# A change to a kernel

A Trainium2 kernel in raw Bass. Each change is traced through the code before it is run; then its result is given, and at the end why.

## The inputs

From the reference program:

~~~python
D_MODEL = 1024
BATCH = 1
SEQ = 512
DEPTH = 1
HEAD_DIM = 64
N_HEADS = 8
N_KV_HEADS = 2
GROUP = N_HEADS // N_KV_HEADS
WINDOW = 128
BLOCK = 128
ATTN_SCALE = HEAD_DIM ** -0.5
ATTN_WIDTH = N_HEADS * HEAD_DIM
KV_WIDTH = N_KV_HEADS * HEAD_DIM
CONV_GROUPS = 8
CONV_WIDTH = CONV_GROUPS * 64
CONV_K = 3
IN_WIDTH = ATTN_WIDTH + 2 * KV_WIDTH + 3 * CONV_WIDTH + 2 * D_MODEL
D_FF = 2816
FFN_CONV_K = 3
NORM_EPS = 1e-5
DEPTH_2 = 2
CHUNK = 64
MIX_WIDTH = D_MODEL
ATT_HEADS = 8
ATT_HEAD_DIM = 64
ATT_WIDTH = ATT_HEADS * ATT_HEAD_DIM
LEFT_CHUNKS = 8
BAND = (LEFT_CHUNKS + 1) * CHUNK
REL_CLIP = 256
RET_HEADS = 4
RET_HEAD_DIM = 128
RET_WIDTH = RET_HEADS * RET_HEAD_DIM
SPLIT_WIDTHS = (ATT_WIDTH, ATT_WIDTH, ATT_WIDTH, ATT_WIDTH,
                RET_WIDTH, RET_WIDTH, RET_WIDTH, RET_WIDTH)
IN_WIDTH_2 = sum(SPLIT_WIDTHS)
EPS = 1e-6
ROPE_BASE = 10000.0
NEG_INF = -1e30
_drawn_inputs = setup_inputs
def setup_inputs(seed=0):
    out = dict(first_inputs(seed))
    for name, value in second_inputs(seed + 1).items():
        if name != "x":
            out[name + "_2"] = value
    return out
def setup_inputs(seed=0):
    import zlib
    import numpy as np
    out = dict(_drawn_inputs(seed))
    spreads = {}
    factors = {'sinks': 7.599, 'ffn_norm': 2.922, 'rel_bias_2': 8.0, 'final_gain_2': 2.867}
    for name, (base, spread) in spreads.items():
        noise = np.random.default_rng([zlib.crc32(name.encode()), seed]).standard_normal(out[name].shape)
        drawn = base * np.exp(spread * noise) if base else spread * noise
        out[name] = __import__('jax').numpy.asarray(drawn.astype(out[name].dtype))
    for name, factor in factors.items():
        out[name] = (out[name] * factor).astype(out[name].dtype)
    return out
~~~

## The kernel

This version passes the check below. Parts that the changes do not touch are left out, as marked.

~~~python
from contextlib import ExitStack
import numpy as np
import concourse.bass as bass
from concourse import mybir
F32 = mybir.dt.float32
F32R = mybir.dt.float32r
I32 = mybir.dt.int32
ALU = mybir.AluOpType
ACT = mybir.ActivationFunctionType
P = 128
SEQ = 512
NB = SEQ // P
D = 1024
KT = D // P
D_FF = 2816
FT = D_FF // P
BAND = 639
MASKED = -1e30
NO_MAX = -3e38
EPS1, EPS2 = 1e-5, 1e-6
RET_HEADS, RET_DIM = 4, 128
IN1, BRANCH, OUT1, UP, DOWN = 0, 34, 42, 50, 94
IN2, OUT2, LAYER_UNITS = 116, 148, 40
# ... lines 24 to 38 left out
        decay = np.exp(np.abs(c - p) * log_g) * RET_DIM ** -0.5
# ... lines 40 to 45 left out
def two_pi_parts(scale):
    rest, parts = 2 * np.pi * scale, []
    for _ in range(5):
        unit = 2.0 ** (np.floor(np.log2(rest)) - 8)
        part = np.floor(rest / unit) * unit
        parts.append(float(part))
        rest -= part
    return parts
# ... lines 54 to 57 left out
):
    constants = nc.inline_tensor(shape_constants(), name="shape_constants")
    constants = constants if isinstance(constants, bass.AP) else constants.ap()
    band_rows = nc.dram_tensor("band_rows", (16, BAND + 1), F32, kind="Internal").ap()
    base = (nc.sbuf_base + 63) // 64 * 64
    K = 1024
    placed = [base]
    def keep(name, shape, dt):
        size = int(np.prod(shape[1:])) * 4
        t = nc.alloc_sbuf_tensor_at(name, shape, dt, offset=placed[0])
        placed[0] += (size + 31) // 32 * 32
        return t
    raw = keep("raw", [P, 2, 8, 256], F32)
    w_hi = keep("w_hi", [P, 4, 8, P], F32R)
    w_lo = keep("w_lo", [P, 4, 8, P], F32R)
    h = keep("h", [P, KT, SEQ], F32)
# ... lines 74 to 81 stand in the diff
    cols = keep("cols", [P, N_COLS], F32)
    taps = keep("taps", [P, 132], F32)
    gg = keep("gg", [P, KT], F32)
    sink_cols = keep("sink_cols", [P, 8], F32)
    consts = keep("consts", [P, 2], F32)
    peak = keep("peak", [P, 2, 2], F32)
    neg_peak = keep("neg_peak", [P, 2, 2], F32)
# ... lines 89 to 95 stand in the diff
        end = region + int(kb * K) + size
        assert end <= 229344, (name, end - 229344)
        return nc.alloc_sbuf_tensor_at(name, shape, dt, offset=region + int(kb * K))
# ... lines 99 to 101 left out
    bias_rows = at("bias_rows", [16, 513], F32, 18)
# ... lines 103 to 131 left out
    v2 = at("v2", [P, NB, SEQ], F32, 20)
    rq = at("rq", [P, 4, SEQ], F32, 28)
    rk = at("rk", [P, 4, SEQ], F32, 36)
# ... lines 135 to 154 stand in the diff
    aux = [nc.alloc_psum_tensor(f"aux{i}", [P, SEQ], F32) for i in range(4)]
    def sem(name):
        return nc.alloc_semaphore(name)
# ... lines 158 to 163 stand in the diff
    out_stored = sem("out_stored")
    hi_ready = sem("hi_ready")
    lo_ready = sem("lo_ready")
    unit_done = sem("unit_done")
# ... lines 168 to 176 left out
    sq_ready = sem("sq_ready")
# ... lines 178 to 184 stand in the diff
    conv_made = sem("conv_made")
# ... lines 186 to 207 left out
    g_ready = sem("g_ready")
# ... lines 209 to 214 left out
    ret_read = sem("ret_read")
# ... lines 216 to 222 stand in the diff
    angle_ready = sem("angle_ready")
    rotary_ready = sem("rotary_ready")
# ... lines 225 to 235 left out
        def then(self, instruction):
            self.n += 1
            instruction.then_inc(self.semaphore, 1)
        def settle(self):
            self.engine.wait_ge(self.semaphore, self.n)
# ... lines 241 to 249 left out
    def _(sp):
# ... lines 251 to 270 left out
        for i in range(11):
# ... lines 272 to 277 left out
            sp.wait_ge(lo_ready, 2 * n - 2)
            for j in range(2):
                dst = raw[:, n % 2, 4 * j:4 * j + 4, :].rearrange("p (k c) n -> p k (c n)", c=2)
                src = pair[j].rearrange("p k c n -> p k (c n)")
                sp.dma_start(dst, src).then_inc(raw_loaded[n % 2], 16)
        for layer in range(LAYERS):
# ... lines 284 to 300 stand in the diff
            sp.wait_ge(out_ready, b + 1)
            sp.dma_start(out[0, b * P:(b + 1) * P, :], out_rows[:, b, :]).then_inc(out_stored, 16)
        sp.wait_ge(out_stored, 16 * NB)
    @block.tensor
    def _(pe):
        def products(u, bank, rows, right_hi, right_lo, first, last, waits=None):
            for j, r in enumerate(rows):
# ... lines 308 to 312 left out
                done = pe.matmul(bank, lo, right_hi[j], start=False, stop=last and j == len(rows) - 1)
# ... lines 314 to 318 left out
        def project(u, phase, order=tuple(range(KT)), middle=None, hi=x_hi, lo=x_lo, ready=x_ready,
                    wait=False):
            operands_wait(u)
            bank = main[u % 4][:]
# ... lines 323 to 325 left out
            for part in range(2):
                some = order[4 * part:4 * part + 4]
                done = products(u, bank, some, [hi[:, k, :] for k in some], [lo[:, k, :] for k in some],
                                part == 0, part == 1, lambda j, part=part: tile_wait(4 * part + j))
# ... lines 330 to 338 stand in the diff
            done.then_inc(v_turned, 1)
        def mix(i, step, blocks, value, turned):
# ... lines 341 to 343 left out
            for half in range(2):
                for j, kb in enumerate(blocks):
                    done = pe.matmul(aux[3][:, half * P:(half + 1) * P], value(kb),
# ... lines 347 to 393 left out
        for u in range(IN1, BRANCH):
# ... lines 395 to 399 left out
            project(u, 0, wait=u == 0, middle=(lambda u=u: slot1(first_slot(u))) if attends else None)
# ... lines 401 to 407 stand in the diff
        for u in range(BRANCH, OUT1):
# ... lines 409 to 415 left out
            products(u, aux[u % 4][:], range(4, 8), [conv_hi[:, k, :] for k in range(4)],
                     [conv_lo[:, k, :] for k in range(4)], True, True).then_inc(unit_done, 1)
        for u in range(OUT1, UP):
            project(u, 0, hi=merged_hi, lo=merged_lo, ready=merged_ready, wait=u == OUT1)
# ... lines 420 to 426 stand in the diff
            for j in (2 * panel, 2 * panel + 1):
                half, k = j // 11, 2 * (j % 11)
                if half == 1 and k == 0 and c == 0:
                    pe.wait_ge(bank_empty, emptied(DOWN - 1))
                pe.wait_ge(g_ready, k + 2)
                for ch in range(2):
                    bank = (main if half else aux)[2 * c + ch][:]
                    done = products(u, bank, [4 * (j % 2) + ch, 4 * (j % 2) + 2 + ch],
# ... lines 435 to 441 left out
        for layer in range(LAYERS):
# ... lines 443 to 445 left out
            def ret_mix(r, layer=layer):
                n = 16 * layer + r
                head, j = divmod(r, NB)
                pe.wait_ge(ret_decayed, n + 1)
                if j == 0:
                    if n:
                        pe.wait_ge(ret_read, 4 * layer + head)
                    pe.wait_ge(v_ready, 1 + 8 * layer + 4 + head + 1)
                pe.matmul(aux[2][:, j * P:SEQ], rv[:, j, head * P:(head + 1) * P],
                          decayed[:, r % 2, 0:SEQ - j * P], start=j == 0, stop=j == NB - 1,
                          skip_group_check=True).then_inc(ret_mixed, 1)
            def ret_slot(r, layer=layer):
# ... lines 458 to 468 stand in the diff
                        pe.wait_ge(ret_decayed, n - 1)
                    if j == 0:
                        pe.wait_ge(rotated, 8 * layer + 4 + head + 1)
                    pe.matmul(aux[r % 2][:, 0:SEQ - j * P], rk[:, head, j * P:(j + 1) * P],
                              rq[:, head, j * P:SEQ], start=True, stop=True).then_inc(ret_scored, 1)
            for i in range(32):
                u = u0 + i
                def slot(s, i=i, layer=layer):
# ... lines 477 to 486 left out
                    if 24 <= s < 42:
# ... lines 488 to 505 stand in the diff
                    turn_out = i - 1
# ... lines 507 to 509 left out
                    for b in range(NB):
                        done = pe.transpose(aux[turn_out % 2][:, b * P:(b + 1) * P],
                                            scaled[:, turn_out % 2, b * P:(b + 1) * P], ident[:])
                    done.then_inc(out_turned, 1)
        pe.wait_ge(scaled_ready, KT)
        pe.wait_ge(out_copied, KT - 2)
# ... lines 516 to 526 stand in the diff
        act.dma_start(x_rows[:], x[0].rearrange("(b p) d -> p b d", p=P)).then_inc(x_loaded, 16)
# ... lines 528 to 536 left out
                      conv_w[0].rearrange("j (t p) -> (j t) p", p=P)).then_inc(vec_loaded, 16)
# ... lines 538 to 544 stand in the diff
            if u >= UNITS:
                return
            n = u // 2
            act.wait_ge(raw_loaded[n % 2], 32 * (n // 2 + 1))
            if u >= 4:
                act.wait_ge(unit_done, u - 3)
            act.activation(w_hi[:, u % 4, :, :], raw[:, n % 2, :, (u % 2) * P:(u % 2 + 1) * P],
                           ACT.Copy).then_inc(hi_ready, 1)
        def input_tile(n, k, gain, two=False):
            act.activation(x_hi[:, k, :], h[:, k, :], ACT.Copy, scale=gain).then_inc(x_hi_ready, 1)
            square(n, k, two)
        def square(n, k, two=False):
            if n >= 1:
                act.wait_ge(sq_added, n)
            if two:
# ... lines 560 to 568 stand in the diff
                negative = neg_peak[:, i % 2, half:half + 1]
                if sink is not None:
                    head = sink + half
# ... lines 572 to 589 left out
        for u in range(4):
            split(u)
        act.wait_ge(cols_ready, 1)
# ... lines 593 to 599 stand in the diff
        def attn_round(t):
            act.wait_ge(mixed_read, 4 * t + 4)
            act.activation(attn_hi[:, t, :], q1[:, t, :], ACT.Copy).then_inc(attn_hi_ready, 1)
# ... lines 603 to 641 left out
        for u in range(BRANCH, OUT1):
            m = u - BRANCH
            for g in range(2):
# ... lines 645 to 647 left out
                done = act.activation(gates[:, tile, :], gates[:, tile, :], ACT.Sigmoid,
                                      bias=cols[:, C_BIN + 18 + tile:C_BIN + 19 + tile])
            done.then_inc(gate_ready, 1)
            act.wait_ge(unit_done, u + 1)
            split(u + 4)
            act.wait_ge(merge_made, m + 1)
            act.activation(merged_hi[:, m, :], gates[:, m, :], ACT.Copy).then_inc(merged_hi_ready, 1)
        for u in range(OUT1, UP):
            m = u - OUT1
            act.wait_ge(unit_done, u + 1)
# ... lines 658 to 669 stand in the diff
            act.activation(target, up_in[:, u % 2, 2:SEQ + 2], ACT.Copy,
                           scale=taps[:, 88 + tile:89 + tile]).then_inc(conv_started, 1)
            act.wait_ge(up_made, u - UP + 1)
            if part < 2:
                act.activation(target, target, ACT.Silu).then_inc(silu_ready, 1)
            else:
# ... lines 676 to 684 stand in the diff
                    n = (0 if panel == 5 else 4) + 2 * c + ch
                    k = DOWN_ORDER[n]
                    act.wait_ge(bank_empty, DOWN + n + 1)
                    input_tile(2 * KT + n, k, gg[:, k:k + 1], two=True)
        blocks2 = lambda s: s % NB + 1
        for layer in range(LAYERS):
            u0 = IN2 + LAYER_UNITS * layer
            def slot2(s, layer=layer):
                attention_slot(s, 16 + 16 * layer, blocks2, soft2, turned2, lambda s: None)
            def ret_norm(head, layer=layer):
                act.wait_ge(ret_read, 4 * layer + head + 1)
                act.activation(squares[:, head % 2, :], rq[:, head, :], ACT.Square)\
# ... lines 697 to 725 stand in the diff
                    target = (v2 if i <= 12 else rv)[:, :, t * P:(t + 1) * P]
                    act.activation(target, aux[3][:].rearrange("p (b d) -> p b d", b=NB), ACT.Copy)\
# ... lines 728 to 748 left out
            for i in range(8):
# ... lines 750 to 756 left out
                else:
                    square(n, i)
                    if i >= 1:
                        act.wait_ge(out_turned, i)
                        act.activation(out_rows[:, :, (i - 1) * P:i * P],
                                       aux[(i - 1) % 2][:].rearrange("p (b d) -> p b d", b=NB), ACT.Copy)\
                            .then_inc(out_copied, 1)
# ... lines 764 to 771 stand in the diff
        def split(u):
            if u >= UNITS:
                return
            n = u // 2
            dve.wait_ge(hi_ready, u + 1)
            if u >= 4:
                dve.wait_ge(unit_done, u - 3)
            dve.tensor_tensor(w_lo[:, u % 4, :, :], raw[:, n % 2, :, (u % 2) * P:(u % 2 + 1) * P],
                              w_hi[:, u % 4, :, :].bitcast(F32), ALU.subtract).then_inc(lo_ready, 1)
        def input_rest(n, k, gain):
# ... lines 782 to 794 stand in the diff
            else:
                dve.scalar_tensor_tensor(target, main[u % 4][:], scale, factor[:], ALU.mult, ALU.mult)\
# ... lines 797 to 835 left out
        for k in range(KT):
# ... lines 837 to 840 left out
            if k >= 1:
                dve.wait_ge(h_ready, k)
# ... lines 843 to 853 stand in the diff
# ... lines 854 to 924 left out
        def add_residual(u, k, bank):
            dve.tensor_tensor(h[:, k, :], bank, h[:, k, :], ALU.add).then_inc(bank_empty, 1)
        for u in range(OUT1, UP):
            m = u - OUT1
            dve.wait_ge(unit_done, u + 1)
            split(u + 4)
            add_residual(u, m, main[u % 4][:])
            if m >= 1:
# ... lines 933 to 939 stand in the diff
            split(u + 4)
            if u == UP:
                dve.wait_ge(factor_ready, 2)
                dve.wait_ge(ident_ready, 3)
            tile = 2 * i + part % 2 + (FT if part >= 2 else 0)
            if u >= UP + 2:
                dve.wait_ge(up_made, u - UP - 1)
            apply_factor(u, up_in[:, u % 2, 2:SEQ + 2])
            target = (gate_y if part < 2 else val_y)[:, part % 2, :]
# ... lines 949 to 953 left out
            dve.scalar_tensor_tensor(target, up_in[:, u % 2, 0:SEQ], taps[:, tile:tile + 1], target,
                                     ALU.mult, ALU.add).then_inc(up_made, 1)
            if part >= 2:
                k = 2 * i + part - 2
                dve.wait_ge(up_made, u - UP + 1)
                dve.wait_ge(silu_ready, k + 1)
                dve.tensor_tensor(target, target, gate_y[:, part % 2, :], ALU.mult).then_inc(g_made, 1)
                dve.wait_ge(g_made, k + 1)
# ... lines 962 to 971 stand in the diff
                    add_residual(u, DOWN_ORDER[n], (aux if panel == 5 else main)[2 * c + ch][:])
                for ch in range(2):
                    n = (0 if panel == 5 else 4) + 2 * c + ch
# ... lines 975 to 1008 stand in the diff
                i = 16 + 16 * layer + s
                t, b = divmod(s, NB)
# ... lines 1011 to 1017 left out
            def ret_slot(r, layer=layer):
                n = 16 * layer + r
                if r < 16:
                    head, j = divmod(r, NB)
                    dve.wait_ge(ret_scored, n + 1)
                    if r >= 2:
                        dve.wait_ge(ret_mixed, n - 1)
                    width = SEQ - j * P
                    dve.tensor_tensor(decayed[:, r % 2, 0:width], aux[r % 2][:, 0:width],
                                      decay[:, head, 0:width], ALU.mult).then_inc(ret_decayed, 1)
                if r >= 4 and r % 4 == 0 and r <= 16:
# ... lines 1029 to 1057 stand in the diff
                dve.wait_ge(y_hi_ready, 8 * layer + t + 1)
                dve.tensor_tensor(y_lo[:, t, :], gate2[:, u % 4, :], y_hi[:, t, :].bitcast(F32),
                                  ALU.subtract).then_inc(y_ready, 1)
            for i in range(32):
# ... lines 1062 to 1085 stand in the diff
                    apply_factor(u, k2[:, i - 4, :])
                elif i < 12 or 20 <= i < 24:
# ... lines 1088 to 1120 left out
            for i in range(8):
# ... lines 1122 to 1128 left out
                else:
# ... lines 1130 to 1132 left out
                    dve.tensor_scalar(scaled[:, i % 2, :], h[:, i, :], cols[:, C_FGAIN + i:C_FGAIN + i + 1],
                                      None, ALU.mult).then_inc(scaled_ready, 1)
# ... lines 1135 to 1154 stand in the diff
                           pattern=[[-1, P]], channel_multiplier=1).then_inc(ident_ready, 1)
        steps.then(pool.affine_select(out=window[:], in_=window[:], compare_op=ALU.is_gt, fill=MASKED,
                                      base=0, pattern=[[1, 256]], channel_multiplier=-1))
        steps.settle()
        steps.then(pool.affine_select(out=window[:], in_=window[:], compare_op=ALU.is_ge, fill=MASKED,
                                      base=P, pattern=[[-1, 256]], channel_multiplier=1))
        steps.settle()
        pool.memset(conv_in[:, 0:2], 0.0).then_inc(ident_ready, 1)
        def add_squares(n, which, first):
            target = sum_sq[:, which, :]
# ... lines 1165 to 1167 left out
        def gather(n0, norms_read, two=False):
            for k in range(KT):
                pool.wait_ge(sq_ready, n0 + k + 1)
                if k == 0 and norms_read:
                    pool.wait_ge(norm_summed, norms_read)
                if two:
                    steps.then(add_squares(n0 + k, 1, k == 0))
                if k:
                    pool.wait_ge(sq_added, n0 + k)
                add_squares(n0 + k, 0, k == 0).then_inc(sq_added, 1)
                if two:
                    steps.settle()
# ... lines 1180 to 1185 left out
        for layer in range(LAYERS):
            pool.wait_ge(rel_loaded, 16 * (layer + 1))
            pool.memset(rel[0:64, :, 0:64], MASKED).then_inc(masked, 1)
            for n in range(8 * layer, 8 * layer + 8):
                pool.wait_ge(swap_ready, n + 1)
                if n == 0:
                    pool.wait_ge(rotary_ready, 2)
                steps.then(pool.tensor_tensor(swapped[:], swapped[:], sin_t[:], ALU.mult))
                steps.settle()
# ... lines 1195 to 1201 stand in the diff
        "w_in_2", "w_out_2", "rel_bias_2", "final_gain_2"]
_OUT = ((1, 512, 1024), "float32")
# ... lines 1204 to 1221 left out
~~~

## The check

Each version is built for the chip and then run in the instruction-level simulator with its race detector on. The run must end, and the outputs must be finite and agree with the reference within bounds. A version can fail by a data race, a semaphore race, a deadlock, NaN or inf, wrong values, a read of memory that it has not written, or a refusal by the build. The simulator fills memory that was never written with NaN and refuses most reads of bytes that still belong to an earlier tile.

## Change 1, to the kernel above

~~~diff
--- before.py
+++ after.py
@@ -74,8 +74,9 @@
     x_hi = keep("x_hi", [P, KT, SEQ], F32R)
     x_lo = keep("x_lo", [P, KT, SEQ], F32R)
     factor = keep("factor", [P, SEQ], F32)
-    factor_tmp = keep("factor_tmp", [P, SEQ], F32)
+    diagonal = keep("diagonal", [P, NB, P], F32)
     sum_sq = keep("sum_sq", [P, 2, SEQ], F32)
+    squares_at = placed[0]
     squares = keep("squares", [P, 2, SEQ], F32)
     ident = keep("ident", [P, P], F32)
     mean = keep("mean", [P, P], F32)
@@ -89,7 +90,8 @@
     total = keep("total", [P, 2, 2], F32)
     sink_exp = keep("sink_exp", [P, 2, 2], F32)
     share = keep("share", [P, 2, 2], F32)
-    r_tok = keep("r_tok", [P, NB], F32)
+    r_tok = keep("r_tok", [P, 2, NB], F32)
+    ones = keep("ones", [P, P], F32)
     region = placed[0]
     def at(name, shape, dt, kb):
         size = int(np.prod(shape[1:])) * 4
@@ -135,20 +137,19 @@
     rv = at("rv", [P, NB, SEQ], F32, 44)
     rel = at("rel", [P, 8, SEQ], F32, 52)
     decay = at("decay", [P, RET_HEADS, SEQ], F32, 68)
-    cos_t = at("cos_t", [P, SEQ], F32, 76)
-    sin_t = at("sin_t", [P, SEQ], F32, 78)
+    cos_t = at("cos_t", [P, SEQ], F32, 92)
+    sin_t = at("sin_t", [P, SEQ], F32, 94)
     soft2 = at("soft2", [P, 2, 2, SEQ], F32, 80)
     turned2 = at("turned2", [P, 2, SEQ], F32, 88)
-    straight = at("straight", [P, SEQ], F32, 92)
-    swapped = at("swapped", [P, SEQ], F32, 94)
+    straight = at("straight", [P, SEQ], F32, 76)
+    swapped = at("swapped", [P, SEQ], F32, 78)
     gate2 = at("gate2", [P, 4, SEQ], F32, 80)
     decayed = at("decayed", [P, 2, SEQ], F32, 88)
     y_hi = at("y_hi", [P, KT, SEQ], F32R, 8)
     y_lo = at("y_lo", [P, KT, SEQ], F32R, 52)
-    pos_i = at("pos_i", [P, SEQ], I32, 80)
-    angle = at("angle", [P, SEQ], F32, 82)
-    turns_i = at("turns_i", [P, SEQ], I32, 84)
-    turns_f = at("turns_f", [P, SEQ], F32, 86)
+    angle = at("angle", [P, SEQ], F32, 88)
+    turns_i = nc.alloc_sbuf_tensor_at("turns_i", [P, SEQ], I32, offset=squares_at)
+    turns_f = nc.alloc_sbuf_tensor_at("turns_f", [P, SEQ], F32, offset=squares_at + 4 * SEQ)
     out_rows = at("out_rows", [P, NB, D], F32, 28)
     scaled = at("scaled", [P, 2, SEQ], F32, 44)
     main = [nc.alloc_psum_tensor(f"main{i}", [P, SEQ], F32) for i in range(4)]
@@ -158,6 +159,7 @@
     x_loaded = sem("x_loaded")
     vec_loaded = sem("vec_loaded")
     raw_loaded = [sem("raw_loaded0"), sem("raw_loaded1")]
+    bias_loaded = sem("bias_loaded")
     band_stored = sem("band_stored")
     rel_loaded = sem("rel_loaded")
     const_loaded = sem("const_loaded")
@@ -178,7 +180,12 @@
     sq_added = sem("sq_added")
     norm_summed = sem("norm_summed")
     norm_inverted = sem("norm_inverted")
+    root_ready = sem("root_ready")
+    diagonal_ready = sem("diagonal_ready")
+    factor_spread = sem("factor_spread")
     factor_ready = sem("factor_ready")
+    decay_loaded = sem("decay_loaded")
+    pos_loaded = sem("pos_loaded")
     biased = sem("biased")
     v_turned = sem("v_turned")
     v_ready = sem("v_ready")
@@ -216,7 +223,10 @@
     ret_squared = sem("ret_squared")
     ret_summed = sem("ret_summed")
     ret_inverted = sem("ret_inverted")
-    ret_factor = sem("ret_factor")
+    ret_root_ready = sem("ret_root_ready")
+    ret_diagonal = sem("ret_diagonal")
+    ret_spread = sem("ret_spread")
+    ret_normed = sem("ret_normed")
     y_made = sem("y_made")
     y_hi_ready = sem("y_hi_ready")
     y_ready = sem("y_ready")
@@ -284,17 +294,6 @@
             n0 = (IN2 + LAYER_UNITS * layer) // 2
             for i in range(16):
                 projection(n0 + i, w_in_2[layer], IN2_PANELS[i])
-                if i == 0:
-                    sp.wait_ge(unit_done, IN2 + LAYER_UNITS * layer)
-                    sp.wait_ge(band_stored, 16)
-                    src = bass.AP(band_rows.tensor, 8 * layer * (BAND + 1),
-                                  [[1, P], [BAND + 1, 8], [1, SEQ]])
-                    sp.dma_start(rel[:], src).then_inc(rel_loaded, 16)
-                    if layer == 0:
-                        sp.dma_start(decay[:].rearrange("p h s -> p (h s)"),
-                                     constants[:, 0:RET_HEADS * SEQ]).then_inc(const_loaded, 16)
-                        sp.dma_start(pos_i[:], positions_2.rearrange("(a s) -> a s", a=1)
-                                     .to_broadcast((P, SEQ))).then_inc(const_loaded, 16)
             for i in range(4):
                 projection(n0 + 16 + i, w_out_2[layer], 256 * i)
         for b in range(NB):
@@ -330,9 +329,22 @@
                 if part == 0 and middle:
                     middle()
             done.then_inc(unit_done, 1)
-        def sum_norm(index, which, bank, count):
+        def sum_tokens(column, squared):
+            for b in range(NB):
+                done = pe.matmul(aux[3][:, column + b:column + b + 1], squared[:, b * P:(b + 1) * P],
+                                 mean[:, 0:1], start=True, stop=True)
+            return done
+        def sum_norm(count, norms=1):
             pe.wait_ge(sq_added, count)
-            pe.matmul(bank, mean[:], sum_sq[:, which, :], start=True, stop=True).then_inc(norm_summed, 1)
+            for which in range(norms):
+                done = sum_tokens(NB * which, sum_sq[:, which, :])
+            done.then_inc(norm_summed, 1)
+        def spread_factor(index):
+            pe.wait_ge(diagonal_ready, index + 1)
+            if index == 3:
+                pe.wait_ge(factor_ready, 3)
+            pe.matmul(aux[3][:], ones[:], diagonal[:].rearrange("p b s -> p (b s)"),
+                      start=True, stop=True).then_inc(factor_spread, 1)
         def turn_v(source, index, bank):
             for b in range(NB):
                 done = pe.transpose(bank[:, b * P:(b + 1) * P], source[:, b * P:(b + 1) * P], ident[:])
@@ -401,7 +413,9 @@
             if attends:
                 slot1(first_slot(u) + 1)
             if u == 0:
-                sum_norm(0, 0, aux[3][:], KT)
+                sum_norm(KT)
+            if u == 1:
+                spread_factor(0)
             if u == 6:
                 pe.wait_ge(biased, 6)
                 turn_v(v_raw, 0, aux[3])
@@ -420,7 +434,9 @@
         for u in range(UP, DOWN):
             project(u, 1, wait=u == UP)
             if u == UP:
-                sum_norm(1, 0, aux[3][:], 2 * KT)
+                sum_norm(2 * KT)
+            if u == UP + 1:
+                spread_factor(1)
         for u in range(DOWN, IN2):
             panel, c = divmod(u - DOWN, 2)
             pe.wait_ge(lo_ready, u + 1)
@@ -458,11 +474,16 @@
                 n = 16 * layer + r
                 if 1 <= r <= 16:
                     ret_mix(r - 1)
-                if r >= 6 and (r - 6) % 4 == 0 and r <= 18:
+                if r >= 6 and (r - 6) % 4 == 0:
                     head = (r - 6) // 4
                     pe.wait_ge(ret_squared, 4 * layer + head + 1)
-                    pe.matmul(aux[3][:], mean[:], squares[:, head % 2, :], start=True, stop=True)\
-                        .then_inc(ret_summed, 1)
+                    if head:
+                        pe.wait_ge(ret_normed, 4 * layer + head)
+                    sum_tokens(0, squares[:, head % 2, :]).then_inc(ret_summed, 1)
+                if r >= 8 and (r - 8) % 4 == 0:
+                    pe.wait_ge(ret_diagonal, 4 * layer + (r - 8) // 4 + 1)
+                    pe.matmul(aux[3][:], ones[:], diagonal[:].rearrange("p b s -> p (b s)"),
+                              start=True, stop=True).then_inc(ret_spread, 1)
                 if r < 16:
                     head, j = divmod(r, NB)
                     if n >= 2:
@@ -488,18 +509,19 @@
                         if s == 26:
                             pe.wait_ge(v_ready, 1 + 8 * layer + 4)
                         slot2(s - 24)
-                    if 44 <= s < 63:
-                        if s == 50:
+                    if s >= 43:
+                        if s == 49:
                             pe.wait_ge(v_ready, 1 + 8 * layer + 8)
-                        ret_slot(s - 44)
+                        ret_slot(s - 43)
                 order = tuple(DOWN_ORDER) if layer == 0 else tuple(range(KT))
                 project(u, 2 + layer, order=order, wait=i == 0, middle=lambda i=i: slot(2 * i))
                 slot(2 * i + 1)
-                if layer == 0 and i == 1:
-                    sum_norm(2, 0, aux[2][:], 3 * KT)
-                    sum_norm(3, 1, aux[3][:], 3 * KT)
-                if layer == 1 and i == 0:
-                    sum_norm(4, 0, aux[3][:], 4 * KT)
+                if i == 0:
+                    sum_norm((3 + layer) * KT, 2 - layer)
+                if i == 1:
+                    spread_factor(2 + 2 * layer)
+                if i == 2 and layer == 0:
+                    spread_factor(3)
             for i in range(8):
                 project(u0 + 32 + i, layer, hi=y_hi, lo=y_lo, ready=y_ready, wait=i == 0)
                 if layer == LAYERS - 1 and i >= 1:
@@ -516,11 +538,7 @@
         for b in range(NB):
             done = pe.transpose(aux[1][:, b * P:(b + 1) * P], scaled[:, 1, b * P:(b + 1) * P], ident[:])
         done.then_inc(out_turned, 1)
-        pe.wait_ge(sq_added, 5 * KT)
-        for b in range(NB):
-            done = pe.matmul(aux[3][:, b:b + 1], sum_sq[:, 0, b * P:(b + 1) * P], mean[:, 0:1],
-                             start=True, stop=True)
-        done.then_inc(norm_summed, 1)
+        sum_norm(5 * KT)
     @block.scalar
     def _(act):
         steps = Steps(act, scalar_step)
@@ -538,7 +556,7 @@
         act.dma_start(tap_rows[:], ffn_conv_w[0].rearrange("j (t c) -> (j t) c", c=P)
                       .rearrange("(a p) c -> p a c", a=2)).then_inc(vec_loaded, 16)
         act.dma_start(sink_cols[:], sinks.to_broadcast((P, 8))).then_inc(vec_loaded, 16)
-        act.dma_start(bias_rows[:], rel_bias_2.rearrange("l h r -> (l h) r")).then_inc(band_stored, 16)
+        act.dma_start(bias_rows[:], rel_bias_2.rearrange("l h r -> (l h) r")).then_inc(bias_loaded, 16)
         act.dma_start(consts[:], constants[:, RET_HEADS * SEQ:RET_HEADS * SEQ + 2])\
             .then_inc(const_loaded, 16)
         def split(u):
@@ -560,9 +578,12 @@
                 act.activation(squares[:, 1, :], h[:, k, :], ACT.Square,
                                scale=cols[:, C_FIN + k:C_FIN + k + 1])
             act.activation(squares[:, 0, :], h[:, k, :], ACT.Square).then_inc(sq_ready, 1)
-        def norm_factor(index, target):
+        def norm_root(index, norms):
             act.wait_ge(norm_inverted, index + 1)
-            act.activation(target, factor_tmp[:], ACT.Sqrt).then_inc(factor_ready, 1)
+            act.activation(r_tok[:, 0:norms, :], r_tok[:, 0:norms, :], ACT.Sqrt).then_inc(root_ready, 1)
+        def spread(index, target):
+            act.wait_ge(factor_spread, index + 1)
+            act.activation(target[:], aux[3][:], ACT.Copy).then_inc(factor_ready, 1)
         def exps(i, n, soft, sink=None):
             for half in range(2):
                 act.wait_ge(peak_ready, 2 * i + half + 1)
@@ -593,7 +614,8 @@
         for k in range(KT):
             act.wait_ge(h_ready, k + 1)
             input_tile(k, k, cols[:, C_MIX + k:C_MIX + k + 1])
-        norm_factor(0, factor[:])
+        norm_root(0, 1)
+        spread(0, factor)
         blocks1 = lambda s: min(s % NB + 1, 2)
         def slot1(s):
             attention_slot(s, 0, blocks1, soft1, turned1, lambda s: 2 * (s // NB))
@@ -658,12 +680,13 @@
             split(u + 4)
             act.wait_ge(bank_empty, u + 1)
             input_tile(KT + m, m, cols[:, C_FFN + m:C_FFN + m + 1])
+        norm_root(1, 1)
         for u in range(UP, DOWN):
             i, part = divmod(u - UP, 4)
             act.wait_ge(unit_done, u + 1)
             split(u + 4)
             if u == UP:
-                norm_factor(1, factor[:])
+                spread(1, factor)
             tile = 2 * i + part % 2 + (FT if part >= 2 else 0)
             act.wait_ge(bank_empty, u + 1)
             target = (gate_y if part < 2 else val_y)[:, part % 2, :]
@@ -676,9 +699,16 @@
                 k = 2 * i + part - 2
                 act.wait_ge(g_made, k + 1)
                 act.activation(g_hi[:, k, :], target, ACT.Copy).then_inc(g_hi_ready, 1)
+        act.wait_ge(g_ready, FT)
+        act.dma_start(turns_i[:], positions_2.rearrange("(a s) -> a s", a=1).to_broadcast((P, SEQ)))\
+            .then_inc(pos_loaded, 16)
         for u in range(DOWN, IN2):
             act.wait_ge(unit_done, u + 1)
             split(u + 4)
+            if u == DOWN + 7:
+                act.wait_ge(angle_ready, 2)
+                act.activation(sin_t[:], sin_t[:], ACT.Sin).then_inc(rotary_ready, 1)
+                act.activation(cos_t[:], cos_t[:], ACT.Sin).then_inc(rotary_ready, 1)
             panel, c = divmod(u - DOWN, 2)
             if panel in (5, 10):
                 for ch in range(2):
@@ -697,29 +727,36 @@
                     .then_inc(ret_squared, 1)
             def ret_root(head, layer=layer):
                 act.wait_ge(ret_inverted, 4 * layer + head + 1)
-                act.activation(factor_tmp[:], factor_tmp[:], ACT.Sqrt).then_inc(ret_factor, 1)
+                act.activation(r_tok[:, 0, :], r_tok[:, 0, :], ACT.Sqrt).then_inc(ret_root_ready, 1)
             def slot(s, layer=layer):
                 if 24 <= s < 42:
                     slot2(s - 24)
-                r = s - 44
-                if 5 <= r <= 17 and (r - 5) % 4 == 0:
-                    ret_norm((r - 5) // 4)
-                if 7 <= r <= 19 and (r - 7) % 4 == 0:
+                r = s - 43
+                if 4 <= r <= 16 and r % 4 == 0:
+                    ret_norm(r // 4 - 1)
+                if r >= 7 and (r - 7) % 4 == 0:
                     ret_root((r - 7) // 4)
+            act.wait_ge(unit_done, u0)
+            if layer == 0:
+                act.wait_ge(band_stored, 16)
+            src = bass.AP(band_rows.tensor, 8 * layer * (BAND + 1), [[1, P], [BAND + 1, 8], [1, SEQ]])
+            act.dma_start(rel[:], src).then_inc(rel_loaded, 16)
+            if layer == 0:
+                act.dma_start(decay[:].rearrange("p h s -> p (h s)"),
+                              constants[:, 0:RET_HEADS * SEQ]).then_inc(decay_loaded, 16)
             for i in range(32):
                 u = u0 + i
                 slot(2 * i)
-                act.wait_ge(unit_done, u + 1)
-                split(u + 4)
-                if layer == 0 and i == 1:
-                    norm_factor(2, swapped[:])
-                    norm_factor(3, factor[:])
-                    for which in range(2):
-                        act.wait_ge(angle_ready, which + 1)
-                        act.activation((sin_t, cos_t)[which][:], (sin_t, cos_t)[which][:], ACT.Sin)\
-                            .then_inc(rotary_ready, 1)
-                if layer == 1 and i == 0:
-                    norm_factor(4, factor[:])
+                if i != 0:
+                    act.wait_ge(unit_done, u + 1)
+                    split(u + 4)
+                if i == 0:
+                    act.wait_ge(unit_done, u + 1)
+                    split(u + 4)
+                    norm_root(2 + layer, 2 - layer)
+                    spread(2 + 2 * layer, factor)
+                    if layer == 0:
+                        spread(3, swapped)
                 if 9 <= i <= 12 or 21 <= i <= 24:
                     t = i - 9 if i <= 12 else i - 21
                     act.wait_ge(v_turned, 1 + 8 * layer + (t if i <= 12 else 4 + t) + 1)
@@ -764,8 +801,7 @@
         act.wait_ge(out_turned, KT)
         act.activation(out_rows[:, :, (KT - 1) * P:], aux[1][:].rearrange("p (b d) -> p b d", b=NB),
                        ACT.Copy).then_inc(out_copied, 1)
-        act.wait_ge(norm_inverted, 6)
-        act.activation(r_tok[:], r_tok[:], ACT.Sqrt).then_inc(factor_ready, 1)
+        norm_root(4, 1)
     @block.vector
     def _(dve):
         steps = Steps(dve, vector_step)
@@ -782,13 +818,21 @@
             dve.wait_ge(x_hi_ready, n + 1)
             dve.scalar_tensor_tensor(x_lo[:, k, :], h[:, k, :], gain, x_hi[:, k, :].bitcast(F32),
                                      ALU.mult, ALU.subtract).then_inc(x_ready, 1)
-        def invert_norm(index, bank, eps, scale=1.0):
+        def invert_norm(index, eps, two=False):
             dve.wait_ge(norm_summed, index + 1)
-            if index:
-                dve.wait_ge(factor_ready, index)
-            steps.then(dve.tensor_scalar(factor_tmp[:], bank, scale, eps, ALU.mult, ALU.add))
+            steps.then(dve.tensor_scalar(r_tok[:, 0, :], aux[3][:, 0:NB], eps, None, ALU.add))
             steps.settle()
-            dve.reciprocal(factor_tmp[:], factor_tmp[:]).then_inc(norm_inverted, 1)
+            if two:
+                steps.then(dve.scalar_tensor_tensor(r_tok[:, 1, :], r_tok[:, 0, :], EPS2,
+                                                    aux[3][:, NB:2 * NB], ALU.mult, ALU.add))
+                steps.settle()
+            norms = slice(0, 2 if two else 1)
+            dve.reciprocal(r_tok[:, norms, :], r_tok[:, norms, :]).then_inc(norm_inverted, 1)
+        def make_diagonal(which):
+            for b in range(NB):
+                done = dve.tensor_scalar(diagonal[:, b, :], ident[:], r_tok[:, which, b:b + 1], None,
+                                         ALU.mult)
+            done.then_inc(diagonal_ready, 1)
         def apply_factor(u, target, scale=None):
             if scale is None:
                 dve.tensor_tensor(target, main[u % 4][:], factor[:], ALU.mult).then_inc(bank_empty, 1)
@@ -843,11 +887,13 @@
                 input_rest(k - 1, k - 1, cols[:, C_MIX + k - 1:C_MIX + k])
         dve.wait_ge(h_ready, KT)
         input_rest(KT - 1, KT - 1, cols[:, C_MIX + KT - 1:C_MIX + KT])
-        dve.wait_ge(band_stored, 16)
+        dve.wait_ge(bias_loaded, 16)
         dve.tensor_copy(band[:, 0:383], bias_rows[:, 129:512])
         dve.tensor_copy(band[:, 383:BAND], bias_rows[:, 512:513].to_broadcast((16, 256)))
         dve.memset(band[:, BAND:BAND + 1], 0.0).then_inc(band_ready, 1)
-        invert_norm(0, aux[3][:], EPS1)
+        invert_norm(0, EPS1)
+        dve.wait_ge(root_ready, 1)
+        make_diagonal(0)
         def slot1(s):
             if s < 16:
                 n = min(s % NB + 1, 2)
@@ -933,7 +979,9 @@
                 input_rest(KT + m - 1, m - 1, cols[:, C_FFN + m - 1:C_FFN + m])
         dve.wait_ge(bank_empty, UP)
         input_rest(2 * KT - 1, KT - 1, cols[:, C_FFN + KT - 1:C_FFN + KT])
-        invert_norm(1, aux[3][:], EPS1)
+        invert_norm(1, EPS1)
+        dve.wait_ge(root_ready, 2)
+        make_diagonal(0)
         for u in range(UP, DOWN):
             i, part = divmod(u - UP, 4)
             dve.wait_ge(unit_done, u + 1)
@@ -962,10 +1010,45 @@
                 dve.wait_ge(g_hi_ready, k + 1)
                 dve.tensor_tensor(g_lo[:, k, :], target, g_hi[:, k, :].bitcast(F32), ALU.subtract)\
                     .then_inc(g_ready, 1)
+        def take_turns(coarse):
+            steps.settle()
+            steps.then(dve.tensor_scalar(turns_f[:], angle[:], 1.0 / (2 * np.pi * coarse), None, ALU.mult))
+            steps.settle()
+            steps.then(dve.tensor_copy(turns_i[:], turns_f[:]))
+            steps.settle()
+            steps.then(dve.tensor_copy(turns_f[:], turns_i[:]))
+            for part in two_pi_parts(coarse):
+                steps.settle()
+                steps.then(dve.scalar_tensor_tensor(angle[:], turns_f[:], -part, angle[:],
+                                                    ALU.mult, ALU.add))
+        def rotary_step(step):
+            if step == 0:
+                dve.wait_ge(pos_loaded, 16)
+                dve.wait_ge(const_loaded, 16)
+                steps.then(dve.tensor_copy(angle[:], turns_i[:]))
+                steps.settle()
+                steps.then(dve.tensor_scalar(angle[:], angle[:], consts[:, 0:1], None, ALU.mult))
+            elif step < 4:
+                take_turns((2.0 ** 18, 2.0 ** 9, 1.0)[step - 1])
+            else:
+                steps.settle()
+                steps.then(dve.tensor_scalar(angle[:], angle[:], float(np.float32(3.1415925)),
+                                             float(np.float32(-3.1415925)), ALU.min, ALU.max))
+                steps.settle()
+                dve.tensor_scalar(sin_t[:], angle[:], consts[:, 1:2], None, ALU.mult)\
+                    .then_inc(angle_ready, 1)
+                steps.then(dve.tensor_scalar(turns_f[:], angle[:], -1.0, None, ALU.mult))
+                steps.settle()
+                steps.then(dve.tensor_tensor(turns_f[:], turns_f[:], angle[:], ALU.max))
+                steps.settle()
+                dve.tensor_scalar(cos_t[:], turns_f[:], -1.0, float(np.float32(np.pi / 2)),
+                                  ALU.mult, ALU.add).then_inc(angle_ready, 1)
         for u in range(DOWN, IN2):
             dve.wait_ge(unit_done, u + 1)
             split(u + 4)
             panel, c = divmod(u - DOWN, 2)
+            if DOWN + 2 <= u < DOWN + 7:
+                rotary_step(u - DOWN - 2)
             if panel in (5, 10):
                 for ch in range(2):
                     n = (0 if panel == 5 else 4) + 2 * c + ch
@@ -975,34 +1058,6 @@
                     k = DOWN_ORDER[n]
                     dve.wait_ge(bank_empty, DOWN + n + 1)
                     input_rest(2 * KT + n, k, gg[:, k:k + 1])
-        def rotary_angles():
-            dve.wait_ge(const_loaded, 48)
-            steps.then(dve.tensor_copy(angle[:], pos_i[:]))
-            steps.settle()
-            steps.then(dve.tensor_scalar(angle[:], angle[:], consts[:, 0:1], None, ALU.mult))
-            for coarse in (2.0 ** 18, 2.0 ** 9, 1.0):
-                steps.settle()
-                steps.then(dve.tensor_scalar(turns_f[:], angle[:], 1.0 / (2 * np.pi * coarse), None,
-                                             ALU.mult))
-                steps.settle()
-                steps.then(dve.tensor_copy(turns_i[:], turns_f[:]))
-                steps.settle()
-                steps.then(dve.tensor_copy(turns_f[:], turns_i[:]))
-                for part in two_pi_parts(coarse):
-                    steps.settle()
-                    steps.then(dve.scalar_tensor_tensor(angle[:], turns_f[:], -part, angle[:],
-                                                        ALU.mult, ALU.add))
-            steps.settle()
-            steps.then(dve.tensor_scalar(angle[:], angle[:], float(np.float32(3.1415925)),
-                                         float(np.float32(-3.1415925)), ALU.min, ALU.max))
-            steps.settle()
-            dve.tensor_scalar(sin_t[:], angle[:], consts[:, 1:2], None, ALU.mult).then_inc(angle_ready, 1)
-            steps.then(dve.tensor_scalar(turns_f[:], angle[:], -1.0, None, ALU.mult))
-            steps.settle()
-            steps.then(dve.tensor_tensor(turns_f[:], turns_f[:], angle[:], ALU.max))
-            steps.settle()
-            dve.tensor_scalar(cos_t[:], turns_f[:], -1.0, float(np.float32(np.pi / 2)), ALU.mult, ALU.add)\
-                .then_inc(angle_ready, 1)
         for layer in range(LAYERS):
             u0 = IN2 + LAYER_UNITS * layer
             def slot2(s, layer=layer):
@@ -1029,29 +1084,39 @@
                     head = r // 4 - 1
                     dve.wait_ge(ret_mixed, 16 * layer + r)
                     dve.tensor_copy(rq[:, head, :], aux[2][:]).then_inc(ret_read, 1)
-                if 6 <= r <= 18 and (r - 6) % 4 == 0:
+                if r >= 6 and (r - 6) % 4 == 0:
                     head = (r - 6) // 4
                     dve.wait_ge(ret_summed, 4 * layer + head + 1)
-                    if head:
-                        dve.wait_ge(ret_factor, 4 * layer + head)
-                    steps.then(dve.tensor_scalar(factor_tmp[:], aux[3][:], 8.0, EPS2, ALU.mult, ALU.add))
+                    steps.then(dve.tensor_scalar(r_tok[:, 0, :], aux[3][:, 0:NB], 8.0, EPS2,
+                                                 ALU.mult, ALU.add))
                     steps.settle()
-                    dve.reciprocal(factor_tmp[:], factor_tmp[:]).then_inc(ret_inverted, 1)
-                if 7 <= r <= 19 and (r - 7) % 4 == 0:
+                    dve.reciprocal(r_tok[:, 0, :], r_tok[:, 0, :]).then_inc(ret_inverted, 1)
+                if r >= 7 and (r - 7) % 4 == 0:
                     head = (r - 7) // 4
-                    dve.wait_ge(ret_factor, 4 * layer + head + 1)
-                    steps.then(dve.tensor_tensor(rq[:, head, :], rq[:, head, :], factor_tmp[:], ALU.mult))
-                    steps.settle()
+                    dve.wait_ge(ret_root_ready, 4 * layer + head + 1)
+                    for b in range(NB):
+                        done = dve.tensor_scalar(diagonal[:, b, :], ident[:], r_tok[:, 0, b:b + 1], None,
+                                                 ALU.mult)
+                    done.then_inc(ret_diagonal, 1)
+                if r >= 8 and (r - 8) % 4 == 0:
+                    head = (r - 8) // 4
+                    dve.wait_ge(ret_spread, 4 * layer + head + 1)
+                    dve.tensor_tensor(rq[:, head, :], aux[3][:], rq[:, head, :], ALU.mult)\
+                        .then_inc(ret_normed, 1)
             def slot(s):
                 if 24 <= s < 42:
                     if s == 24:
                         dve.wait_ge(masked, layer + 1)
                     slot2(s - 24)
-                if s >= 44:
-                    ret_slot(s - 44)
+                if s >= 43:
+                    if s == 43 and layer == 0:
+                        dve.wait_ge(decay_loaded, 16)
+                    ret_slot(s - 43)
             def gate_tile(t, u, layer=layer):
                 dve.wait_ge(silu_ready, 2 * 11 + 8 * layer + t + 1)
                 source = q2[:, t, :] if t < 4 else rq[:, t - 4, :]
+                if t >= 4:
+                    dve.wait_ge(ret_normed, 4 * layer + t - 3)
                 dve.tensor_tensor(gate2[:, u % 4, :], gate2[:, u % 4, :], source, ALU.mult)\
                     .then_inc(y_made, 1)
             def gate_rest(t, u, layer=layer):
@@ -1062,24 +1127,15 @@
                 u = u0 + i
                 slot(2 * i)
                 dve.wait_ge(unit_done, u + 1)
-                if i != 1 or layer != 0:
-                    split(u + 4)
-                if i == 0 and layer == 0:
-                    rotary_angles()
-                    dve.wait_ge(unit_done, u0 + 2)
-                    split(u0 + 5)
-                    invert_norm(2, aux[2][:], EPS1)
-                    dve.wait_ge(norm_summed, 4)
-                    dve.wait_ge(factor_ready, 3)
-                    steps.then(dve.tensor_scalar(factor_tmp[:], aux[2][:], EPS1, EPS2, ALU.add, ALU.mult))
-                    steps.settle()
-                    steps.then(dve.tensor_tensor(factor_tmp[:], aux[3][:], factor_tmp[:], ALU.add))
-                    steps.settle()
-                    dve.reciprocal(factor_tmp[:], factor_tmp[:]).then_inc(norm_inverted, 1)
-                    dve.wait_ge(factor_ready, 4)
-                if i == 0 and layer == 1:
-                    invert_norm(4, aux[3][:], EPS2)
-                    dve.wait_ge(factor_ready, 5)
+                split(u + 4)
+                if i == 0:
+                    invert_norm(2 + layer, EPS2 if layer else EPS1, two=layer == 0)
+                    dve.wait_ge(root_ready, 3 + layer)
+                    make_diagonal(1 - layer)
+                    dve.wait_ge(factor_ready, 3 + 2 * layer)
+                    if layer == 0:
+                        make_diagonal(0)
+                        dve.wait_ge(factor_ready, 4)
                 if i < 4:
                     apply_factor(u, q2[:, i, :], 0.125)
                 elif i < 8:
@@ -1135,20 +1191,18 @@
             if layer < LAYERS - 1:
                 dve.wait_ge(bank_empty, emptied(u0 + 39))
                 input_rest(3 * KT + 7, 7, cols[:, C_GAIN + KT + 7:C_GAIN + KT + 8])
-        dve.wait_ge(norm_summed, 6)
-        steps.then(dve.tensor_scalar(r_tok[:], aux[3][:, 0:NB], EPS2, None, ALU.add))
-        steps.settle()
-        dve.reciprocal(r_tok[:], r_tok[:]).then_inc(norm_inverted, 1)
-        dve.wait_ge(factor_ready, 6)
+        invert_norm(4, EPS2)
+        dve.wait_ge(root_ready, 5)
         dve.wait_ge(out_copied, KT)
         for b in range(NB):
-            dve.tensor_scalar(out_rows[:, b, :], out_rows[:, b, :], r_tok[:, b:b + 1], None, ALU.mult)\
+            dve.tensor_scalar(out_rows[:, b, :], out_rows[:, b, :], r_tok[:, 0, b:b + 1], None, ALU.mult)\
                 .then_inc(out_ready, 1)
     @block.gpsimd
     def _(pool):
         steps = Steps(pool, pool_step)
         steps.then(pool.memset(ident[:], 0.0))
         steps.then(pool.memset(mean[:], 1.0 / D))
+        steps.then(pool.memset(ones[:], 1.0))
         steps.then(pool.memset(window[:], 0.0))
         steps.settle()
         pool.affine_select(out=ident[:], in_=ident[:], compare_op=ALU.not_equal, fill=1.0, base=0,
@@ -1195,7 +1249,7 @@
                 pool.wait_ge(straight_ready, n + 1)
                 target = (rq if n % 8 < 4 else rk)[:, n % 4, :]
                 pool.tensor_tensor(target, straight[:], swapped[:], ALU.add).then_inc(rotated, 1)
-            gather((3 + layer) * KT, 4 + layer)
+            gather((3 + layer) * KT, 3 + layer)
     block_cm.__exit__(None, None, None)
 _INS = ["x", "mix_norm", "w_in", "b_in", "sinks", "conv_w", "w_attn_branch", "w_conv_branch", "w_out",
         "ffn_norm", "w_up", "ffn_conv_w", "w_down", "final_norm", "positions_2", "norm_gain_2",
~~~

### Trace

1. The hunks in order.
 - Buffers: `factor_tmp` becomes `diagonal` [P,4,128]; `squares_at` is recorded; `r_tok` becomes [P,2,NB]; `ones` is added.
 - Region: `cos_t`/`sin_t` go to 92/94 and `straight`/`swapped` to 76/78; `angle` goes to 88; `turns_i`/`turns_f` lie over `squares`; `pos_i` goes.
 - Semaphores: `bias_loaded`, `root_ready`, `diagonal_ready`, `factor_spread`, `decay_loaded`, `pos_loaded` and four `ret_*` names are added; `ret_factor` goes.
 - SP: the `rel`, `decay` and position loads leave this queue.
 - PE: `sum_tokens`, `sum_norm`, `spread_factor`, all on `aux[3]`; retention slots start at 43.
 - ACT: `norm_root`, `spread`, the DMAs, early Sin, retention schedule.
 - DVE: `invert_norm`, `make_diagonal`, `rotary_step`, retention.
 - Pool: memset of `ones`; `gather` norm counts.

2. Space. `diagonal` is 2048 bytes like `factor_tmp`, `r_tok` still takes 32 padded bytes, and `ones` adds 512. The total cannot be formed, because `N_COLS` and several `at` lines are left out. Growth is small.

3. Norm counts. `norm_summed` rises at u=0, UP, layer 0 i=0, layer 1 i=0 and the end: 1 to 5. `invert_norm` indices 0,1,2,3,4 wait for 1 to 5. `norm_root` has the same indices and `root_ready` waits are 1,2,3,4,5. `diagonal_ready` rises once, once, twice, once, so `spread_factor(0..4)` meets 1 to 5. `factor_ready` gets 1,2,3,4,5, and the DVE waits 3 and 4, then 5. Pool's `gather((3 + layer) * KT, 3 + layer)` matches the merged third sum. The counts agree.

4. First norm. Who writes `ident`, `mean` and `ones` before use? `ones` and `mean` are in `steps` and settled. `ident` is finished by an `affine_select` ahead of `gather` on Pool. The DVE waits `norm_summed`, from a PE matmul behind `sq_added` KT, from a later Pool instruction. The PSUM page of the Trainium skill calls the GpSimd queue strict FIFO; an instruction completes when all eight cores are done and each core takes them in order, so the later completion covers the earlier. Closed.

5. `make_diagonal` reads `r_tok` after `dve.wait_ge(root_ready, 1)`, so the ACT square root has landed. The matmul `ones.T @ diagonal` gives each column b*128+s the single nonzero value of that column, on all partitions. Output is 512 fp32, one bank. `sum_tokens` issues four `start=True` matmuls into one bank; the Trainium skill's PSUM page says such a start clears bits and not data, and no column accumulates further, so earlier columns survive.

6. Could PE wait on something stuck behind it? At u=1, PE waits for `diagonal_ready`, whose DVE and ACT work precedes their unit loops; weights 0 to 3 are already split. At UP, ACT's `norm_root(1, 1)` precedes its loop and needs only PE unit UP. Then `spread(1, factor)` needs PE unit UP+1, whose weights were split four units earlier. No cycle.

7. Layer 0, i=0. DVE holds unit u0 until `factor_ready` 4, so PE must run u0+1 and u0+2 first. Both engines call `split(u0 + 4)` before the hold, so weights u0 to u0+4 exist; main banks of u0..u0+2 do not collide. PE issues spread 2 after u0+1 and spread 3 after u0+2. For index 3 `pe.wait_ge(factor_ready, 3)` protects `aux[3]` until ACT has copied it, and DVE's same wait protects `diagonal`. Layer 1 needs only u0+1. Closed.

8. Formula and targets. Before, norm 2 (EPS1) went to `swapped` and the combined one to `factor`. Now `r_tok[1]` = (a0+EPS1)*EPS2 + a1, spread first through `make_diagonal(1)` into `factor`; `r_tok[0]` goes to `swapped`. The values are the same.

9. Rotary step over `squares`. ACT writes `turns_i` by DMA after `g_ready` FT. Pool's reads of `squares` for norm 1 ended before `norm_inverted` 2, which ACT has already awaited. DVE waits `pos_loaded` and `const_loaded` 16, and each step settles before the next. The next writer of `squares` is `input_tile(..., two=True)` at panel 5, u=DOWN+10. ACT has waited `angle_ready` 2 at DOWN+7, after the last `turns_f` read. Steps run at DOWN+2 to DOWN+6. Closed.

10. `angle` at 88 and `cos_t`/`sin_t` at 92/94 are written during DOWN, when `g_hi` and `g_lo` are still read. Their offsets are left out; each is 44 KiB, so 0 to 88 would fit the new offsets exactly, but it cannot be confirmed. The other UP buffers are dead once `g_ready` is FT. `turned2` and `decayed` end at 92, so the tables survive to layer 1. `decay` ends at 76, where `straight` begins.

11. Loads on ACT. `act.wait_ge(unit_done, u0)` covers reads of the old bytes at 52 to 76 in both layers. `rel_loaded` still rises 16 per layer. `decay` is awaited at s=43 through `decay_loaded`. `band_stored` is now raised by the store alone; that store is left out. The bias read by DVE has `bias_loaded` 16.

12. Retention, r=s-43, s up to 63, so r up to 20. PE sums at r=6,10,14,18 and spreads at 8,12,16,20; DVE inverts at 6.., makes diagonals at 7,11,15,19, applies at 8..20; ACT squares at 4,8,12,16 and roots at 7..19. Head 3 ends at s=63, the slot where it was normalised before, so `gate_tile` waiting `ret_normed` finds it already issued on the same engine.

13. `aux[3]` in retention: the first sum at s=49 follows the `v_ready` 1+8*layer+8 wait, so the last value turn has been copied. Later sums wait `ret_normed`, and the spread follows DVE's read through `ret_inverted`, `ret_root_ready`, `ret_diagonal`. `diagonal` is rewritten only after `ret_spread` of the earlier head. Is `decayed` written over `turned2` while PE mixes? DVE waits `ret_scored`, issued after the s=41 mix, and matmuls complete in program order. Closed.

14. A deadlock question remains: ACT at s=47, 51, 55, 59 waits `ret_read` from DVE in the same slot. At s=47, DVE needs PE's `ret_mix(3)`, which needs DVE's slot 46 only. For s=51 on, the gate calls around DVE's slot are left out; nothing printed makes DVE wait for later ACT work before that slot.

15. End: `invert_norm(4, EPS2)` reads `aux[3][:, 0:NB]` after `norm_summed` 5, then `root_ready` 5 guards `r_tok[:, 0, b:b + 1]`. Operands are legal: ACT and DVE read PSUM, and at most one DVE tensor input is PSUM.

16. No printed line gives a fault. The riskiest new access is `turns_i`/`turns_f` over `squares`, closed by `act.wait_ge(angle_ready, 2)` at DOWN+7. Remaining risk lies in the unseen region offsets and slot order. The forecast is a pass.

Verdict before the run: it passes the check (chance of passing: 80 in 100).

### Result

The version passed the check.

## Why change 1 passed

A near version deadlocked:

~~~text
DeadlockException: Deadlock detected!
simulate(): machine quiescent with 10 timeline(s) still parked — deadlock:
  Core 0: DVE waits for ACT, ACT waits for DVE.
  Core 0: DVE is stuck at I-10550 (EventSemaphore, just before kernel.py:818): hi_ready (Sem109) is 120 and must be >= 121. ACT I-8041 (Activation, kernel.py:569) would add 1, but comes 2 instructions after I-8037, where ACT is stuck; 75 more instructions would add to it.
  Core 0: ACT is stuck at I-8037 (Activation, kernel.py:583): norm_inverted (Sem124) is 2 and must be >= 3. DVE I-10557 (Reciprocal, kernel.py:833) would add 1, but comes 4 instructions after I-10550, where DVE is stuck; 2 more instructions would add to it.
[cut]
~~~

From that version to this one (the hunks that bear on the fault; 6 others are left out):

~~~diff
--- before.py
+++ after.py
@@ -745,6 +745,4 @@
                 act.dma_start(decay[:].rearrange("p h s -> p (h s)"),
                               constants[:, 0:RET_HEADS * SEQ]).then_inc(decay_loaded, 16)
-            if layer == 0:
-                norm_root(2, 2)
             for i in range(32):
                 u = u0 + i
@@ -754,8 +752,7 @@
                     split(u + 4)
                 if i == 0:
-                    if layer == 1:
-                        norm_root(3, 1)
                     act.wait_ge(unit_done, u + 1)
                     split(u + 4)
+                    norm_root(2 + layer, 2 - layer)
                     spread(2 + 2 * layer, factor)
                     if layer == 0:
@@ -1253,5 +1250,5 @@
                 target = (rq if n % 8 < 4 else rk)[:, n % 4, :]
                 pool.tensor_tensor(target, straight[:], swapped[:], ALU.add).then_inc(rotated, 1)
-            gather((3 + layer) * KT, 4 + layer)
+            gather((3 + layer) * KT, 3 + layer)
     block_cm.__exit__(None, None, None)
 _INS = ["x", "mix_norm", "w_in", "b_in", "sinks", "conv_w", "w_attn_branch", "w_conv_branch", "w_out",
~~~

The change most easily breaks where layer 0 of the second block starts. There `u0` is 116 (`IN2`), and both ACT and DVE must split weight unit 120 around the third norm.

DVE runs `split(u + 4)` first and only then `invert_norm(2 + layer, ...)`. Its split begins with `dve.wait_ge(hi_ready, u + 1)`, so it needs `hi_ready` 121, which only ACT's `split(120)` gives. This version puts ACT's `split(u + 4)` before `norm_root(2 + layer, 2 - layer)`, so ACT waits for `norm_inverted` 3 only after it has issued that increment.

The near version called `norm_root(2, 2)` before the loop. Its message shows the cycle: DVE wants `hi_ready` 121 and sees 120; ACT wants `norm_inverted` 3 and sees 2, with its activation for `hi_ready` later in its own queue. The deciding rule comes from code and message: an engine cannot reach an increment behind a wait that depends on it.

At `UP` the order `norm_root(1, 1)` before the loop is safe, because DVE also runs `invert_norm(1, EPS1)` before its loop and its first split.

The near version also had `gather((3 + layer) * KT, 4 + layer)`. In layer 0 that waits for a fourth `norm_summed`, whose sum needs that gather's own `sq_added`: a likely second deadlock, not run separately.

The trace in hindsight. The forecast was right. Step 7 decided it: both engines call `split(u0 + 4)` before the hold, so unit 120's weights exist. Step 3 closed the second difference, Pool's `3 + layer`. Step 16 instead named `turns_i`/`turns_f` over `squares` as riskiest; the near run's message says nothing of that access. Steps 2 and 10 rested on left-out allocations and step 14 on left-out gate calls. The pass settles in the simulator that the build had space, that the overlaid regions did not clash, and that the slot order ran to the end; it settles nothing about the chip.

To carry over. When a norm's root moves to another place in one engine's queue, check that every increment the partner engine needs before producing the awaited value is issued ahead of the new wait; also recount semaphore targets when two norm sums are merged into one increment.
